# A change to a kernel

A Trainium2 kernel in raw Bass. Each change is traced through the code before it is run; then its result is given, and at the end why.

## The inputs

From the reference program:

~~~python
D_MODEL = 1024
BATCH = 1
SEQ = 512
DEPTH = 1
SSD_EXPAND = 2
SSD_D_INNER = SSD_EXPAND * D_MODEL
SSD_HEAD_DIM = 64
SSD_N_HEADS = SSD_D_INNER // SSD_HEAD_DIM
SSD_N_GROUPS = 4
SSD_HEADS_PER_GROUP = SSD_N_HEADS // SSD_N_GROUPS
SSD_D_STATE = 128
SSD_CONV_WIDTH = 4
SSD_CHUNK = 128
SSD_CONV_DIM = SSD_D_INNER + 2 * SSD_N_GROUPS * SSD_D_STATE
DT_MIN = 1e-3
DT_MAX = 1e-1
SC_WIDTH = D_MODEL
SC_CONV_WIDTH = 3
N_BRANCHES = 2
D_FF = 2816
FFN_CONV_WIDTH = 3
EPS = 1e-6
IN_SPLIT_SIZES = (SSD_D_INNER, SSD_CONV_DIM, SSD_N_HEADS,
                  SC_WIDTH, SC_WIDTH, SC_WIDTH, N_BRANCHES * D_MODEL)
D_IN_PROJ = sum(IN_SPLIT_SIZES)
HEAD_DIM = 64
MIX_WIDTH = D_MODEL
FOURIER_WIDTH = MIX_WIDTH // 2
ATTN_WIDTH = MIX_WIDTH - FOURIER_WIDTH
N_FOURIER_GROUPS = FOURIER_WIDTH // HEAD_DIM
N_SLOTS = ATTN_WIDTH // HEAD_DIM
DILATED_CONFIGS = ((128, 1), (512, 4), (2048, 16))
N_CFG = len(DILATED_CONFIGS)
N_ATTN_HEADS = N_SLOTS * N_CFG
NORM_EPS = 1e-6
def setup_inputs(seed=0):
    out = dict(first_inputs(seed))
    for name, value in second_inputs(seed + 1).items():
        if name != "x":
            out[name + "_2"] = value
    return out
def setup_inputs(seed=0):
    import zlib
    import numpy as np
    out = dict(_drawn_inputs(seed))
    spreads = {}
    factors = {'mix_post_g': 3.247,
     'ssd_conv_b': 8.0,
     'ssd_d': 4.335,
     'ssd_norm_g': 5.893,
     'ffn_pre_g': 2.853,
     'ffn_post_g': 3.795,
     'ffn_conv_b': 6.899,
     'norm_w_2': 6.819,
     'q_norm_w_2': 8.0,
     'k_norm_w_2': 8.0}
    for name, (base, spread) in spreads.items():
        noise = np.random.default_rng([zlib.crc32(name.encode()), seed]).standard_normal(out[name].shape)
        drawn = base * np.exp(spread * noise) if base else spread * noise
        out[name] = __import__('jax').numpy.asarray(drawn.astype(out[name].dtype))
    for name, factor in factors.items():
        out[name] = (out[name] * factor).astype(out[name].dtype)
    return out
~~~

## The kernel

This version passes the check below. Parts that the changes do not touch are left out, as marked.

~~~python
from contextlib import ExitStack
import numpy as np
import concourse.bass as bass
from concourse import mybir
ALU = mybir.AluOpType
ACT = mybir.ActivationFunctionType
AX = mybir.AxisListType
F32 = mybir.dt.float32
F32R = mybir.dt.float32r
P = 128
S = 512
NT = S // P
D = 1024
DB = D // P
KT = 8
UW = KT * P
EPS = 1e-6
SSD_HEADS, HEADS_G, GROUPS, HP, NSTATE = 32, 8, 4, 64, 128
# ... lines 19 to 31 left out
U_OUT = U_ATT + 4 * N_ATT
U_LAST = U_OUT + DB
UNITS = U_LAST + 1
R_UP = 1
R_ATT = R_UP + 2 * FF_PAIRS
E_GRP = 1
E_MIX = E_GRP + GROUPS * 6
E_UP = E_MIX + 3 * DB
# ... lines 40 to 45 stand in the diff
NORM_A, NORM_B = (0, 1, 2, 4), (3, 5, 6, 7)
OUT_TILES = (0, 1, 2, 4, 5, 6, 3)
_widths = [("ident", P), ("causal", P), ("head_ones", P), ("c", DB), ("ada_b", 48), ("g_pre", DB),
           ("g_post", DB), ("f_pre", DB), ("f_post", DB), ("nw2", DB), ("conv", 24 * 5), ("d_skip", 16),
           ("ssd_g", 16), ("sc_w", DB * 3), ("ffn_w", 2 * FF_PAIRS * 4), ("qk_w", 24), ("dt_bias", 1),
           ("a_log", SSD_HEADS)]
COL = {}
# ... lines 53 to 57 left out
def build(nc, arrays):
    with ExitStack() as ctx:
        KB = 1024
        names = set()
        def at(name, offset, shape, dt=F32):
            assert name not in names
            names.add(name)
            n = 4
            for s in shape[1:]:
                n *= s
            assert BASE + offset + n <= 229344, (name, offset, n)
            return nc.alloc_sbuf_tensor_at(name, shape, dt, offset=BASE + offset)
# ... lines 70 to 81 left out
        def sem(name):
            return ctx.enter_context(nc.semaphore(name))
# ... lines 84 to 87 left out
        ones = keep("ones", [P, P])
        eps = keep("eps", [P, 2])
        mod = keep("mod", [P, 48])
        coef = keep("coef", [P, 4, DB])
        small = keep("small", [P, 32])
        raw = keep("raw", [P, 4, UW])
        w_hi = keep("w_hi", [P, 2, UW], F32R)
        w_lo = keep("w_lo", [P, 2, UW], F32R)
        H_AT = keep.end()
        h_hi = keep("h_hi", [P, DB, S], F32R)
        h_lo = keep("h_lo", [P, DB, S], F32R)
        FREE = keep.end()
# ... lines 100 to 119 left out
        ada_raw = [at(f"ada_raw{i}", FREE + o, [P, S])
                   for i, o in enumerate((112 * KB, 114 * KB, 136 * KB + 256))]
        zs = at("zs", FREE + 116 * KB, [P, 4, S])
        ada_acc = at("ada_acc", FREE + 124 * KB, [P, D])
        g = area(FREE + 128 * KB + 128, FREE + 136 * KB + 256)
        scp = g("scp", [P, S])
        csb = g("csb", [P, S])
        scm = g("scm", [P, 2, P])
        bn = g("bn", [P, 2, P])
        dtN = g("dtN", [P, NT, SSD_HEADS])
# ... lines 130 to 141 stand in the diff
        sc_hi = g("sc_hi", [P, DB, S], F32R)
        sc_lo = g("sc_lo", [P, DB, S], F32R)
        gts = g("gts", [P, 2, 3, S])
        mixf = g("mixf", [P, 2, S])
        xr = at("xr", FREE, [P, NT, D])
        br = at("br", FREE + 16 * KB, [P, NT, D])
        hn = at("hn", FREE + 104 * KB, [P, 4, S])
        dgc = at("dgc", FREE + 116 * KB, [P, 2, D])
        GG_AT = FREE + 128 * KB + 128
        gg = at("gg", GG_AT, [P, 2, D])
        g = area(FREE + 16 * KB, GG_AT)
# ... lines 153 to 156 left out
        g = area(FREE, END)
# ... lines 158 to 160 left out
        bias = g("bias", [P, NT, 6 * P])
# ... lines 162 to 185 left out
        x_res = at("x_res", H_AT, [P, NT, D])
        ps = ctx.enter_context(nc.psum_tensor("ps", [P, 8, S], F32))
        acs_dram = nc.dram_tensor("acs_dram", (SSD_HEADS, S), F32, kind="Internal").ap()
        x2_dram = nc.dram_tensor("x2_dram", (P, NT, D), F32, kind="Internal").ap()
        raw_landed = [sem(f"raw_landed{i}") for i in range(4)]
        split_hi = sem("split_hi")
        split_done = sem("split_done")
        units_done = sem("units_done")
# ... lines 194 to 201 stand in the diff
        row_stats = sem("row_stats")
        row_scaled = sem("row_scaled")
        ada0_steps = sem("ada0_steps")
        mod0_sums = sem("mod0_sums")
# ... lines 206 to 212 stand in the diff
        dt_steps = sem("dt_steps")
        acs_stored = sem("acs_stored")
        dt_turned = sem("dt_turned")
        dt_tokens = sem("dt_tokens")
        ada_in = [sem(f"ada_in{i}") for i in range(3)]
        ada_steps = sem("ada_steps")
# ... lines 219 to 295 left out
        start_at_one = [group_root, chunk_steps, state_steps, mod_ready, gate_steps, biased,
                        pt_ready, decays, sc_steps, y_done, mix_steps, attended, ada_steps, units_done,
# ... lines 298 to 301 left out
        def col(name, i, n=1):
            return tab[:, bass.ds(COL[name] + i, n)]
        def blocks(t, i):
            return t[:, bass.ds(i, 1), :].rearrange("p o s -> p (o s)")
        def per_token(t, chunk, g):
            return t[:, chunk, bass.ds(HEADS_G * g, HEADS_G)].unsqueeze(2).broadcast_to([P, HEADS_G, HP])
        def by_head(t):
            return t.rearrange("p (h c) -> p h c", h=HEADS_G)
        def permuted(t):
            return t.rearrange("p (r i) -> p i r", r=NT)
        def natural(t):
# ... lines 313 to 318 stand in the diff
            return isinstance(p, int) and p == 0
        block = ctx.enter_context(nc.Block())
        @block.sync
        def _(sp):
            for signal in start_at_one:
# ... lines 324 to 344 stand in the diff
            ADA_BEHIND = (5, 5, 5, 6, 6, 7, 11, 11, 16, 16, 17, 18, 19, 20, 20, 21)
            with sp.Fori(1, GROUPS) as g:
                for l in range(5, 5 + N_GRP):
                    stream(U_NEXT + N_GRP * (g - 1) + l, (U_NEXT + l) % 4)
                    for n, behind in enumerate(ADA_BEHIND):
# ... lines 350 to 352 left out
            for l in range(5, N_MIX):
                stream(U_MIX + l, (U_MIX + l) % 4)
# ... lines 355 to 357 left out
            done = U_WO
            loops = (UNITS - done) // 4
            with sp.Fori(0, loops) as i:
                for s in range(4):
                    stream(done + 4 * i + s, (done + s) % 4)
            for u in range(done + 4 * loops, UNITS):
# ... lines 364 to 390 stand in the diff
                     stop=True, last=True, signal=None, each=None):
                if at_k == 0:
                    pe.wait_ge(split_done, u + 1)
                if free is not None:
                    pe.wait_ge(*free)
                for k in range(tiles):
                    if each is not None:
                        pe.wait_ge(each[0], each[1] + each[2] * k)
                    w = slice((at_k + k) * P, (at_k + k + 1) * P)
                    nc.tensor.matmul(ps[:, bank], w_hi[:, slot, w], x_hi[:, k0 + k],
                                     start=start and k == 0, stop=False)
                    nc.tensor.matmul(ps[:, bank], w_hi[:, slot, w], x_lo[:, k0 + k], start=False, stop=False)
                    mm = nc.tensor.matmul(ps[:, bank], w_lo[:, slot, w], x_hi[:, k0 + k],
                                          start=False, stop=stop and k == tiles - 1)
                if signal is not None:
                    mm.then_inc(signal, 1)
                elif last:
                    mm.then_inc(units_done, 1)
            def tiles(u, slot, bank, x_hi, x_lo, at_, of, ready=False, free=None, start=False, signal=None):
                if ready:
                    pe.wait_ge(split_done, u + 1)
# ... lines 412 to 420 left out
            def opening(units, results, x_hi, x_lo, sem_, first, step, free0, free1):
                for k in range(KT + 4):
                    if k < KT:
                        pe.wait_ge(sem_, first + step * k)
                    for n in range(2):
                        t = k - 4 * n
                        if not 0 <= t < KT:
                            continue
                        if t == 0:
                            pe.wait_ge(split_done, units[n] + 1)
                            pe.wait_ge(*(free0, free1)[n])
                        bank, slot, w = results[n] % 2, units[n] % 2, slice(t * P, (t + 1) * P)
                        nc.tensor.matmul(ps[:, bank], w_hi[:, slot, w], x_hi[:, t], start=(t == 0), stop=False,
                                         skip_group_check=True)
                        nc.tensor.matmul(ps[:, bank], w_hi[:, slot, w], x_lo[:, t], start=False, stop=False,
                                         skip_group_check=True)
                        mm = nc.tensor.matmul(ps[:, bank], w_lo[:, slot, w], x_hi[:, t], start=False,
                                              stop=(t == KT - 1), skip_group_check=True)
                        if t == KT - 1:
# ... lines 440 to 452 stand in the diff
                    pe.wait_ge(xn_ready, b - 3)
                for t in range(NT):
# ... lines 455 to 462 stand in the diff
                for c in range(NT):
                    mm = nc.tensor.transpose(ps[:, 5, c * SSD_HEADS:(c + 1) * SSD_HEADS],
                                             dtr[:, 0, c * P:(c + 1) * P], ident[0:SSD_HEADS, 0:SSD_HEADS])
                mm.then_inc(dt_turned, 1)
            def sum_dt():
# ... lines 468 to 480 left out
            def spread_roots(g):
                pe.wait_ge(gate_steps, 1 + 16 * g + 8)
                nc.tensor.matmul(ps[:, 4], ones[:], sct[:], start=True, stop=True).then_inc(group_sum, 1)
# ... lines 484 to 494 left out
            def group(g, first):
                def u_(s):
                    return U_GRP + s if first else U_NEXT + N_GRP * (g - 1) + s
                def conv(j):
                    bank = UNIT_BANKS[(j + 2) % 3 if first else j % 3]
                    if j >= 3:
                        free = (conv_taps, 18 * g + 3 * (j - 3) + 3)
                    elif first:
                        free = (None, (evacuated, 1), None)[j]
                    else:
                        free = ((evacuated, E_GRP + 6 * g), (sc_steps, 1 + 10 * g - 4), (sc_steps, 1 + 10 * g))[j]
                    unit(u_(j), (1 + j) % 2, bank, free)
# ... lines 507 to 523 left out
                def turn(c):
# ... lines 525 to 528 left out
                    cols = slice(c * P, (c + 1) * P)
# ... lines 530 to 541 left out
                def outputs(c):
# ... lines 543 to 546 left out
                    for h in range(HEADS_G):
                        rows, hc = slice(64 * (h % 2), 64 * (h % 2) + 64), slice(h * HP, (h + 1) * HP)
                        out = ps[rows, 6 - 4 * (c % 2), (h // 2) * P:(h // 2 + 1) * P]
                        mm = nc.tensor.matmul(out, xdt[:, c % 2, hc], dec[:, c % 3, h], start=(h < 2),
                                              stop=(c == 0), skip_group_check=True)
                        if c:
# ... lines 553 to 561 stand in the diff
                conv(2)
                if first:
                    sum_dt()
                else:
                    spread_roots(g - 1)
                conv(3)
                conv(4)
                conv(5)
# ... lines 570 to 631 left out
            def by_class(u, slot, x_hi, x_lo, opens=None):
                pe.wait_ge(split_done, u + 1)
# ... lines 634 to 637 left out
                mm.then_inc(units_done, 1)
# ... lines 639 to 646 left out
            def last_by_class(u, slots, operands, n):
                pe.wait_ge(split_done, u + 1)
                for m, r in ((0, 0), (0, 1), (0, 2), (1, 0), (1, 1), (0, 3), (1, 2), (1, 3)):
                    if (m, r) == (1, 0):
                        pe.wait_ge(split_done, u + 2)
                    mm = one_class(r, slots[m], *operands[m], False, m == 1)
                    if r == NT - 1:
                        mm.then_inc(units_done, 1)
# ... lines 655 to 687 left out
            pe.wait_ge(n1["lo"], DB)
# ... lines 689 to 816 left out
            def out_turn(n):
# ... lines 818 to 822 left out
                src = (ufT, sgf)[n % 2]
# ... lines 824 to 826 left out
            def out_tiles(n, last):
                u, bank = U_OUT + n, (R_ATT + n) % 2
# ... lines 829 to 858 left out
            pe.wait_ge(split_done, U_LAST + 1)
            pe.wait_ge(evacuated, E_OUT + 8)
            slot = U_LAST % 2
            for hv in range(2):
                w = slice(hv * S, (hv + 1) * S)
                for t in range(NT):
                    bank = 4 * hv + t
                    out, q = ps[:, bank], slice(t * P, (t + 1) * P)
                    if bank == 7:
                        pe.wait_ge(out_added, DB)
                    nc.tensor.matmul(out, yo_hi[:, 7, q], w_hi[:, slot, w], start=True, stop=False)
                    nc.tensor.matmul(out, yo_hi[:, 7, q], w_lo[:, slot, w], start=False, stop=False)
                    nc.tensor.matmul(out, yo_lo[:, 7, q], w_hi[:, slot, w], start=False,
                                     stop=True).then_inc(out_sums, 1)
        @block.scalar
        def _(act):
# ... lines 875 to 894 stand in the diff
            act.wait_ge(units_done, 1 + 1)
            A(dtr[:, 0], ps[0:SSD_HEADS, 0], ACT.Identity,
              bias=tab[0:SSD_HEADS, COL["dt_bias"]:COL["dt_bias"] + 1]).then_inc(evacuated, 1)
            def group(g, first):
                def load_abc(c):
# ... lines 900 to 903 left out
                    src = acs_dram[bass.ds(HEADS_G * g, HEADS_G), c * P:(c + 1) * P]
                    act.dma_start(abc[:, c % 3], src.unsqueeze(0).broadcast_to([P, HEADS_G, P])
                                  ).then_inc(abc_in[c % 3], 16)
                def out_of(s):
                    act.wait_ge(units_done, 1 + (U_GRP if first else U_NEXT + N_GRP * (g - 1)) + s + 1)
                def bias_in(j):
# ... lines 910 to 912 left out
                    bank = ps[:, UNIT_BANKS[(j + 2) % 3 if first else j % 3]]
                    A(cv[:, j % 2], bank, ACT.Identity, bias=col("conv", (6 * g + j) * 5 + 4),
                      scale=col("conv", (6 * g + j) * 5 + 3)).then_inc(conv_biased, 1)
# ... lines 916 to 921 left out
                def skips():
                    act.wait_ge(conv_out, 6 * g + 6)
                    act.wait_ge(gate_steps, 1 + 16 * g)
                    for b in range(4):
                        A(yg[:, b], xcT[:, b], ACT.Identity, scale=col("d_skip", 4 * g + b)).then_inc(skip_ready, 1)
                def z(b):
# ... lines 928 to 930 left out
                    A(zs[:, b], ps[:, UNIT_BANKS[(b + 2) % 3]], ACT.Silu).then_inc(evacuated, 1)
                def decay(c):
# ... lines 933 to 935 left out
                    for h in range(HEADS_G):
                        A(dec[:, c % 3, h], abc[:, c % 3, h], ACT.Relu,
                          bias=acsN[:, c, bass.ds(HEADS_G * g + h, 1)], scale=-1.0)
# ... lines 939 to 942 left out
                def sc_copy(q):
# ... lines 944 to 946 left out
                    A(csb[:], ps[:, UNIT_BANKS[0]], ACT.Copy).then_inc(evacuated, 1)
# ... lines 948 to 954 left out
                if first:
# ... lines 956 to 958 left out
                    A(dtw[:, 1], dtw[:, 1], ACT.Exp, scale=-1.0).then_inc(dt_act, 1)
# ... lines 960 to 1012 left out
            def roots(g):
                act.wait_ge(group_sum, 2 * g + 1)
                A(small[:, 8:12], ps[:, 4, 0:4], ACT.Sqrt, bias=eps[:, 0:1], scale=1.0 / S).then_inc(group_root, 1)
# ... lines 1016 to 1029 left out
            for i, part in enumerate(MIX_PARTS):
# ... lines 1031 to 1034 left out
                act.wait_ge(units_done, 1 + U_MIX + i + 1)
# ... lines 1036 to 1054 left out
            act.dma_start(xr[:], arrays["x_classes"]).then_inc(x2_in, 16)
            act.wait_ge(coef_ready, 3)
            A(small[:, 24:25], eps[:, 0:1], ACT.Sqrt)
            def norm(n, unit_no, then, scale, shift):
                def root(m, first, r):
                    act.wait_ge(n["squared"], m + 1)
                    A(small[:, first + 4 + r:first + 5 + r], small[:, first + r:first + 1 + r],
                      ACT.Sqrt, bias=eps[:, 0:1], scale=1.0 / D).then_inc(n["root"], 1)
                def product(r):
                    if r < NT - 1:
                        act.wait_ge(n["product"], r + 1)
                    else:
                        act.wait_ge(units_done, 1 + unit_no + 1)
                    A(halves(br[:, r]), banks_of(r), ACT.Square, accum_out=small[:, 8 + r:9 + r]).then_inc(n["squared"], 1)
                    root(NORM_A[r], 8, r)
                def residual(r):
                    act.wait_ge(n["added"], r + 1)
                    A(br[:, r], xr[:, r], ACT.Square, accum_out=small[:, 20 + r:21 + r]).then_inc(n["squared"], 1)
                    root(NORM_B[r], 20, r)
                def rows(r):
                    act.wait_ge(n["inverse"], NORM_B[r] + 1)
                    A(br[:, r], xr[:, r], ACT.Copy, scale=small[:, 28 + r:29 + r]).then_inc(n["rows_act"], 1)
# ... lines 1077 to 1086 left out
                def full(b):
                    act.wait_ge(n["turned"], b + 1)
                    if b >= 4:
                        act.wait_ge(n["lo"], b - 3)
                    A(hn[:, b % 4], ps[:, b], ACT.Identity, scale=scale(b), **shift(b)).then_inc(n["full_act"], 1)
                def hi(b):
                    act.wait_ge(n["full_dve" if b % 2 else "full_act"], b // 2 + 1)
                    A(h_hi[:, b], hn[:, b % 4], ACT.Copy).then_inc(n["hi"], 1)
# ... lines 1095 to 1103 left out
            def up_round(i):
                def tap_in(j):
                    act.wait_ge(units_done, 1 + U_UP + 4 * i + j + 1)
                    if not is_first(i):
                        act.wait_ge(ffn_steps, 4 * (i - 1) + 2 * (j // 2) + 1)
                    A(fcv[:, j], ps[:, j], ACT.Identity, bias=col("ffn_w", 16 * i + 4 * j + 3),
                      scale=col("ffn_w", 16 * i + 4 * j + 2)).then_inc(evacuated, 1)
# ... lines 1111 to 1113 left out
                def hi(p):
# ... lines 1115 to 1128 left out
            def loads():
                act.dma_start(wfb[:], arrays["w_fourier"]).then_inc(wf_in, 16)
                act.dma_start(dhd[:], arrays["dft_head"]).then_inc(wf_in, 16)
                act.dma_start(x2_dram, xr[:]).then_inc(x2_stored, 16)
                act.dma_start(dft[:], arrays["dft"]).then_inc(att_in, 16)
                act.dma_start(bias[:], arrays["dist"]).then_inc(att_in, 16)
# ... lines 1135 to 1140 left out
            def take(p, j):
                act.wait_ge(units_done, 1 + U_ATT + N_ATT * p + j + 1)
                bank = ps[:, (R_ATT + j) % 2]
                first = is_first(p)
                if j < 6:
# ... lines 1146 to 1151 left out
                    A(qsq_hi[:], bank, ACT.Square).then_inc(evacuated, 1)
                elif j < 9:
                    if not (first and j == 6):
                        act.wait_ge(v_turned, 3 * p + j - 6)
                    A(vT[:], bank, ACT.Copy).then_inc(evacuated, 1)
                elif j == 9:
                    if not first:
                        act.wait_ge(fv_done, 2 * p)
                    A(ufT[:], bank, ACT.Copy).then_inc(evacuated, 1)
                elif j == 10:
                    if not first:
                        act.wait_ge(yf_steps, 4 * p - 1)
                    A(sgf[:], bank, ACT.Silu).then_inc(evacuated, 1)
                else:
                    if not first:
                        act.wait_ge(gate_moved, p)
                    A(sga_next[:], bank, ACT.Silu).then_inc(evacuated, 1)
                if 1 <= j <= 6:
# ... lines 1170 to 1173 left out
                    A(qrt[:, m % 3], ps[:, 7], ACT.Sqrt, bias=eps[:, 1:2] if m < 3 else eps[:, 0:1],
                      scale=1.0 if m < 3 else 1.0 / HP).then_inc(qk_root, 1)
# ... lines 1176 to 1201 left out
            def scale_bias(r):
                A(bias[:, r], bias[:, r], ACT.Copy, scale=0.25).then_inc(bias_scaled, 1)
# ... lines 1204 to 1212 left out
            act.wait_ge(n2["lo"], DB)
# ... lines 1214 to 1237 left out
            act.wait_ge(units_done, 1 + U_OUT)
            for hv in range(2):
                cols = slice(hv * S, (hv + 1) * S)
                act.dma_start(x_res[:, :, cols], x2_dram[:, :, cols]).then_inc(x_res_in[hv], 16)
            def take_out(n):
                act.wait_ge(units_done, 1 + U_OUT + n + 1)
# ... lines 1244 to 1262 left out
            out = arrays["out"].rearrange("(i r) d -> i r d", r=NT)
            for hv in range(2):
                for t in range(NT):
                    cols = slice(hv * S, (hv + 1) * S)
                    act.wait_ge(out_steps, 4 * hv + t + 1)
                    act.dma_start(out[:, t, cols], x_res[:, t, cols]).then_inc(out_stored, 16)
            act.wait_ge(out_stored, 16 * 8)
        @block.vector
        def _(dve):
            V = nc.vector
            TT, STT, TS = V.tensor_tensor, V.scalar_tensor_tensor, V.tensor_scalar
# ... lines 1274 to 1314 stand in the diff
                n_dt[0] += 1
                dve.wait_ge(dt_steps, n_dt[0])
            def dt_chain():
                e, z, dt = dtw[:, 1], dtw[:, 4], dtN[:].rearrange("p c h -> p (c h)")
                dve.wait_ge(dt_act, 2)
                dt_step(TS(dtw[:, 2], ps[:, 5, 0:P], 0.0, None, ALU.max))
                dve.wait_ge(dt_act, 3)
                dt_step(TS(dtw[:, 3], e, 2.0, None, ALU.add))
                dt_step(V.reciprocal(dtw[:, 4], dtw[:, 3]))
                dt_step(TT(dtw[:, 3], e, dtw[:, 4], ALU.mult))
                dt_step(TT(z, dtw[:, 3], dtw[:, 3], ALU.mult))
                dt_step(TS(dtw[:, 5], z, 1.0 / 15, None, ALU.mult))
                for k in (13, 11, 9, 7, 5, 3):
                    dt_step(STT(dtw[:, 5], dtw[:, 5], 1.0 / k, z, ALU.add, ALU.mult))
                dt_step(STT(dtw[:, 6], dtw[:, 5], 1.0, dtw[:, 3], ALU.add, ALU.mult))
# ... lines 1330 to 1336 left out
            def ada_piece(a, n):
# ... lines 1338 to 1340 left out
                if k == 0:
                    dve.wait_ge(mod_sums, 1 + a)
                    TS(part, ada_raw[n % 3][:], w, None, ALU.mult).then_inc(ada_steps, 1)
                else:
                    dve.wait_ge(ada_steps, 1 + 16 * a + n - 1)
                    STT(part, ada_raw[n % 3][:], w, part, ALU.mult, ALU.add).then_inc(ada_steps, 1)
# ... lines 1347 to 1349 left out
            def take_mod(a):
                dve.wait_ge(mod_sums, 1 + a + 1)
                TT(mod[:, bass.ds(16 + 8 * a, 8)], ps[:, 7, 0:8], col("ada_b", 16 + 8 * a, 8),
                   ALU.add).then_inc(mod_ready, 1)
            def invert_roots(g):
                dve.wait_ge(group_root, 1 + g + 1)
                V.reciprocal(small[:, 12:16], small[:, 8:12]).then_inc(gate_steps, 1)
                dve.wait_ge(gate_steps, 1 + 16 * g + 7)
                TT(sct[:].rearrange("p (c t) -> p c t", c=NT), ident.unsqueeze(1).broadcast_to([P, NT, P]),
                   small[:, 12:16].unsqueeze(2).broadcast_to([P, NT, P]), ALU.mult).then_inc(gate_steps, 1)
# ... lines 1360 to 1364 left out
            def y_los(g, bs):
                for b in bs:
                    dve.wait_ge(y_hi_ready, 4 * g + b + 1)
                    TT(y_lo[:, b], yg[:, b], y_hi[:, b].bitcast(F32), ALU.subtract).then_inc(gate_steps, 1)
            def add_projected(g, n, unit_no, bank):
                if n % 2 == 0:
                    dve.wait_ge(half_done, 4 * g + n // 2 + 1)
                else:
                    dve.wait_ge(units_done, 1 + unit_no + 1)
                TT(ssd_acc[:, n], ssd_acc[:, n], ps[:, bank], ALU.add).then_inc(acc_steps, 1)
            def short_out(g, q, unit_no):
                dve.wait_ge(sc_steps, 1 + 10 * g + 5 * q + 4)
                dve.wait_ge(units_done, 1 + unit_no + 1)
                TT(blocks(ysc, 2 * g + q), blocks(ysc, 2 * g + q), ps[:, UNIT_BANKS[2]], ALU.mult).then_inc(sc_steps, 1)
            def group(g, first):
# ... lines 1380 to 1382 left out
                def taps(j):
                    dve.wait_ge(conv_biased, 6 * g + j + 1)
                    bank = UNIT_BANKS[(j + 2) % 3 if first else j % 3]
                    for k in range(3):
# ... lines 1387 to 1389 left out
                        STT(cv[:, j % 2, late:S], ps[:, bank, 0:S - late], col("conv", (6 * g + j) * 5 + k),
                            cv[:, j % 2, late:S], ALU.mult, ALU.add).then_inc(conv_taps, 1)
                def add_y_half(n):
                    add_projected(g - 1, n, u_(6 + n // 2), UNIT_BANKS[n % 3])
                def inputs(c):
                    dve.wait_ge(chunk_inputs, 4 * g + c + 1)
                    dve.wait_ge(y_done, 1 + 4 * g + max(c - 1, 0))
                    TT(scm[:, c % 2], ps[:, 5, 0:P], causal, ALU.mult).then_inc(chunk_steps, 1)
# ... lines 1398 to 1412 left out
                def state(c):
# ... lines 1414 to 1424 left out
                    TT(hst[:, new], hst[:, new], ps[:, 7], ALU.add).then_inc(state_steps, 1)
                def add_y(c):
# ... lines 1427 to 1429 left out
                    TT(y, y, ps[:, 6 - 4 * (c % 2)].rearrange("p (b l) -> p b l", b=4), ALU.add).then_inc(gate_steps, 1)
                def gate():
                    dve.wait_ge(gate_steps, 1 + 16 * g + 4)
                    dve.wait_ge(evacuated, E_GRP + 6 * g + 4)
                    TT(yg[:], yg[:], zs[:], ALU.mult).then_inc(gate_steps, 1)
                def sum_squares():
                    dve.wait_ge(y_squared, g + 1)
                    V.tensor_reduce(sct[:], xcT[:].rearrange("p b t -> p t b"), AX.X, ALU.add).then_inc(gate_steps, 1)
                def short_conv(q):
                    dve.wait_ge(evacuated, E_GRP + 6 * g + 4 + q + 1)
                    dve.wait_ge(units_done, 1 + u_(at_sc + 3 * q + 1) + 1)
                    TT(scp[:], csb[:], ps[:, UNIT_BANKS[1]], ALU.mult).then_inc(sc_steps, 1)
                    for k in (2, 1, 0):
# ... lines 1443 to 1445 left out
                        if k == 2:
                            TS(y, u, w, None, ALU.mult).then_inc(sc_steps, 1)
                        else:
                            STT(y, u, w, y, ALU.mult, ALU.add).then_inc(sc_steps, 1)
# ... lines 1450 to 1535 left out
            TT(coef[:, 1], mod[:, 16:24], col("g_post", 0, DB), ALU.mult).then_inc(coef_ready, 1)
            STT(coef[:, 2], mod[:, 32:40], 1.0, col("f_pre", 0, DB), ALU.add, ALU.mult).then_inc(coef_ready, 1)
            def sc_los(q):
                dve.wait_ge(sc_hi_ready, q + 1)
                TT(sc_lo[:, 4 * q:4 * q + 4], ysc[:, 4 * q:4 * q + 4], sc_hi[:, 4 * q:4 * q + 4].bitcast(F32),
                   ALU.subtract).then_inc(sc_lo_ready, 1)
            def gain_diag(m):
                TT(dgc[:, m].rearrange("p (b c) -> p b c", b=DB), ident.unsqueeze(1).broadcast_to([P, DB, P]),
                   coef[:, 2 * m + 1].unsqueeze(2).broadcast_to([P, DB, P]), ALU.mult).then_inc(gg_diag, 1)
            def mix(j):
                at_ = 4 * j
                dve.wait_ge(evacuated, E_MIX + [p for p in MIX_PARTS if p != LAST_Y].index((j, 2)) + 1)
                TT(gts[:, j % 2, 2], gts[:, j % 2, 2], gts[:, j % 2, 1], ALU.mult).then_inc(mix_steps, 1)
                dve.wait_ge(acc_steps, 8 * last + j + 1)
                TT(gts[:, j % 2, 0], gts[:, j % 2, 0], ssd_acc[:, j], ALU.mult).then_inc(mix_steps, 1)
                dve.wait_ge(mix_steps, 1 + at_ + 2)
                TT(mixf[:, j % 2], gts[:, j % 2, 0], gts[:, j % 2, 2], ALU.add).then_inc(mix_steps, 1)
                dve.wait_ge(mix_hi_ready, j + 1)
                TT(permuted(mix_lo[:, j]), natural(mixf[:, j % 2]), permuted(mix_hi[:, j]).bitcast(F32),
                   ALU.subtract).then_inc(mix_steps, 1)
# ... lines 1556 to 1574 left out
            TT(coef[:, 3], mod[:, 40:48], col("f_post", 0, DB), ALU.mult).then_inc(coef_ready, 1)
# ... lines 1576 to 1579 left out
            def norm(n, m, scale, shift):
                def inverse(k, first, r):
                    dve.wait_ge(n["root"], k + 1)
                    V.reciprocal(small[:, first + r:first + 1 + r],
                                 small[:, first - 4 + r:first - 3 + r]).then_inc(n["inverse"], 1)
                def rows(r):
                    dve.wait_ge(n["inverse"], NORM_B[r] + 1)
                    TS(br[:, r], xr[:, r], small[:, 28 + r:29 + r], None, ALU.mult).then_inc(n["rows"], 1)
                for r in range(NT):
# ... lines 1589 to 1595 left out
                    TT(xr[:, r], xr[:, r], br[:, r], ALU.add).then_inc(n["added"], 1)
# ... lines 1597 to 1601 left out
                def full(b):
                    dve.wait_ge(n["turned"], b + 1)
                    if b >= 4:
                        dve.wait_ge(n["lo"], b - 3)
                    TS(hn[:, b % 4], ps[:, b], scale(b), shift(b), ALU.mult,
                       *((ALU.add,) if shift(b) is not None else ())).then_inc(n["full_dve"], 1)
                def lo(b):
                    dve.wait_ge(n["hi"], b + 1)
                    TT(h_lo[:, b], hn[:, b % 4], h_hi[:, b].bitcast(F32), ALU.subtract).then_inc(n["lo"], 1)
# ... lines 1611 to 1620 left out
            def up_round(i):
                for p in range(2):
                    for j in (2 * p, 2 * p + 1):
                        dve.wait_ge(evacuated, E_UP + 4 * i + j + 1)
                        for k in range(2):
# ... lines 1626 to 1628 left out
                            STT(fcv[:, j, late:S], ps[:, j, 0:S - late], col("ffn_w", 16 * i + 4 * j + k),
                                fcv[:, j, late:S], ALU.mult, ALU.add).then_inc(ffn_taps, 1)
                    dve.wait_ge(ffn_taps, 8 * i + 4 * p + 4)
                    dve.wait_ge(ffn_silu, 2 * i + p + 1)
                    TT(af[:, p], fcv[:, 2 * p], fcv[:, 2 * p + 1], ALU.mult).then_inc(ffn_steps, 1)
                    dve.wait_ge(act_hi_ready, 2 * i + p + 1)
                    TT(permuted(blocks(act_lo, 2 * i + p)), natural(af[:, p]),
                       permuted(blocks(act_hi, 2 * i + p)).bitcast(F32), ALU.subtract).then_inc(ffn_steps, 1)
# ... lines 1637 to 1646 left out
            def split_squares(p, j):
# ... lines 1648 to 1650 left out
                TT(qsq_lo[:], qsq[:], qsq_hi[:].bitcast(F32), ALU.subtract).then_inc(qsq_split, 1)
# ... lines 1652 to 1659 left out
            def split_y(source, gate, y, steps, hi_ready, pair, at_block):
                TT(y[:], source, gate, ALU.mult).then_inc(steps, 1)
                dve.wait_ge(hi_ready, pair + 1)
                TT(blocks(yo_lo, at_block), y[:], blocks(yo_hi, at_block).bitcast(F32),
                   ALU.subtract).then_inc(steps, 1)
# ... lines 1665 to 1680 left out
            def add_bias(a, r, h):
# ... lines 1682 to 1685 left out
                V.tensor_tensor_reduce(
                    pr[:, h], ps[:, 2 + 2 * h:4 + 2 * h].rearrange("p b w -> p (b w)")[:, 0:6 * P], bias[:, r],
                    (-1.0, -0.5)[h], 3e38, ALU.add, ALU.min, stat[:, h, 0:1]).then_inc(biased, 1)
            def normalise(a, r, h):
# ... lines 1690 to 1693 left out
                TS(pr[:, h], pr[:, h], stat[:, h, 2:3], None, ALU.mult).then_inc(normed, 1)
# ... lines 1695 to 1700 left out
            TS(doubled, doubled, 2.0, None, ALU.mult).then_inc(head_doubled, 1)
# ... lines 1702 to 1730 left out
            def add_block(n):
# ... lines 1732 to 1734 left out
                TT(x, x, ps[:, 7].rearrange("p (r c) -> p r c", r=NT), ALU.add).then_inc(out_added, 1)
# ... lines 1736 to 1745 left out
            for m in range(8):
# ... lines 1747 to 1749 left out
                TT(x, x, ps[:, m], ALU.add).then_inc(out_steps, 1)
def lay_out(i):
# ... lines 1752 to 1800 left out
    stream = np.stack([u.reshape(P, UW) for u in units])
# ... lines 1802 to 1828 left out
    dft = np.stack([np.cos(early), np.sin(early)]).reshape(2, NT, P, S // 2).transpose(2, 0, 1, 3)
    ch = 2 * np.pi * (np.outer(np.arange(HP), np.arange(HP)) % HP) / HP
    scale = 1 / np.sqrt(S * HP)
    dft_head = np.stack([np.kron(np.eye(2), m) for m in (np.cos(ch) * scale, -np.sin(ch) * scale)], 1)
# ... lines 1833 to 1837 left out
        dist[:, r, :S] = np.where(far <= 64, -far, MASKED)
        dist[:, r, S:S + P] = np.where(near <= 64, -4.0 * near, MASKED)
        dist[:, r, S + P:] = np.where(near % 4 == 0, -4.0 * near, MASKED)
    wfo = zero((P, 4, P), np.float32)
    wfo[:HP, :, :HP] = f["w_fourier_2"][0::2].transpose(1, 0, 2)
    wfo[HP:, :, HP:] = f["w_fourier_2"][1::2].transpose(1, 0, 2)
# ... lines 1844 to 1850 stand in the diff
        "dft": dft.astype(np.float32),
        "dft_head": dft_head.astype(np.float32),
        "dist": dist.reshape(P, -1).astype(np.float32),
        "w_fourier": wfo,
    }
def kernel(**inputs):
    import concourse.bacc as bacc
    from concourse.bass_utils import run_bass_kernel_spmd
    arrays = {k: np.ascontiguousarray(v) for k, v in lay_out(inputs).items()}
    nc = bacc.Bacc("TRN2", target_bir_lowering=False, num_devices=1)
    a = {k: nc.dram_tensor(k, v.shape, F32, kind="ExternalInput").ap() for k, v in arrays.items()}
    a["out"] = nc.dram_tensor("out", (S, D), F32, kind="ExternalOutput").ap()
    build(nc, a)
    r = run_bass_kernel_spmd(nc, [arrays], core_ids=[0])
    return r.results[0]["out"].reshape(1, S, D)
~~~

## The check

Each version is built for the chip and then run in the instruction-level simulator with its race detector on. The run must end, and the outputs must be finite and agree with the reference within bounds. A version can fail by a data race, a semaphore race, a deadlock, NaN or inf, wrong values, a read of memory that it has not written, or a refusal by the build. The simulator fills memory that was never written with NaN and refuses most reads of bytes that still belong to an earlier tile.

## Change 1, to the kernel above

~~~diff
--- before.py
+++ after.py
@@ -40,6 +40,7 @@
 E_ATT = E_UP + 2 * FF_PAIRS
 E_OUT = E_ATT + 4 * N_ATT
 UNIT_BANKS = (0, 1, 3)
+ON_PE = 2
 LAST_Y = "y"
 MIX_PARTS = ([(0, 0), (0, 1), (1, 0), (1, 1), (0, 2), (1, 2)] + [LAST_Y] * 4 +
              [(j, m) for j in range(2, DB) for m in range(3)])
@@ -130,12 +131,14 @@
         acsN = g("acsN", [P, NT, SSD_HEADS])
         eld = g("eld", [P, NT, HEADS_G])
         g = area(FREE + 32 * KB, FREE + 112 * KB)
+        xn = g("xn", [P, DB, S])
         x_tok = g("x_tok", [P, NT, D])
-        ada0 = g("ada0", [P, 8, D])
-        acc0 = g("acc0", [P, 2, D])
-        xn = g("xn", [P, DB, S])
-        hf = at("hf", FREE + 4 * KB, [P, 2, S])
-        junk = at("junk", FREE, [P, D])
+        ada0 = g("ada0", [P, 4, KT, 2 * P])
+        acc0 = g("acc0", [P, 2, 2 * P])
+        junk = g("junk", [P, D])
+        hf = g("hf", [P, 2, S])
+        sx_hi = at("sx_hi", FREE + 112 * KB, [P, 2, UW], F32R)
+        sx_lo = at("sx_lo", FREE + 120 * KB, [P, 2, UW], F32R)
         g = area(FREE + 32 * KB, END)
         mix_hi = g("mix_hi", [P, DB, S], F32R)
         mix_lo = g("mix_lo", [P, DB, S], F32R)
@@ -194,8 +197,8 @@
         half_done = sem("half_done")
         evacuated = sem("evacuated")
         tab_in = sem("tab_in")
-        x_in = sem("x_in")
-        ada0_in = [sem(f"ada0_in{i}") for i in range(8)]
+        x_in = [sem(f"x_in{i}") for i in range(NT)]
+        ada0_in = [sem(f"ada0_in{i}") for i in range(4)]
         setup = sem("setup")
         acc_cleared = sem("acc_cleared")
         cact_ready = sem("cact_ready")
@@ -206,7 +209,6 @@
         mod0_ready = sem("mod0_ready")
         x_turned = sem("x_turned")
         xn_ready = sem("xn_ready")
-        hf_ready = sem("hf_ready")
         h_hi_ready = sem("h_hi_ready")
         h_lo_ready = sem("h_lo_ready")
         dt_act = sem("dt_act")
@@ -313,6 +315,8 @@
             return t.rearrange("p (i r) -> p i r", r=NT)
         def halves(t):
             return t.rearrange("p (h s) -> p h s", h=2)
+        def weights(slot):
+            return w_hi[:, slot], w_lo[:, slot]
         def banks_of(r):
             return ps[:, 2 * r:2 * r + 2]
         def is_first(p):
@@ -324,21 +328,29 @@
                 sp.sem_inc(signal, 1)
             sp.sem_inc(bias_scaled, NT)
             sp.dma_start(tab[:], arrays["table"]).then_inc(tab_in, 16)
-            sp.dma_start(x_tok[:], arrays["x"]).then_inc(x_in, 16)
-            for k in range(8):
-                sp.dma_start(ada0[:, k], arrays["ada"][k]).then_inc(ada0_in[k], 16)
-            for k in range(8):
-                sp.wait_ge(ada0_steps, k + 1)
-                sp.dma_start(ada0[:, k], arrays["ada"][8 + k]).then_inc(ada0_in[k], 16)
-            for u in range(4):
-                sp.dma_start(raw[:, u], arrays["stream"][u]).then_inc(raw_landed[u], 16)
+            for t in range(NT):
+                sp.dma_start(x_tok[:, t], arrays["x"][:, t]).then_inc(x_in[t], 16)
+            def load_first(b):
+                if b >= 4:
+                    sp.wait_ge(mod0_sums, b - 3)
+                sp.dma_start(ada0[:, b % 4], arrays["ada_first"][b]).then_inc(ada0_in[b % 4], 16)
+            def first_units(us):
+                for u in us:
+                    sp.dma_start(raw[:, u], arrays["stream"][u]).then_inc(raw_landed[u], 16)
+            first_units((0,))
+            load_first(0)
+            load_first(1)
+            first_units((1,))
+            for b in range(2, DB):
+                load_first(b)
+            first_units((2, 3))
             def stream(u, slot):
                 sp.wait_ge(split_done, u - 3)
                 src = arrays["stream"][bass.ds(u, 1)].rearrange("u p w -> (u p) w")
                 sp.dma_start(raw[:, slot], src).then_inc(raw_landed[slot], 16)
             def load_ada(a, n):
                 sp.wait_ge(ada_steps, 1 + 16 * a + max(n - 2, 0))
-                src = arrays["ada"][bass.ds(16 + 8 * a + n // 2, 1)].rearrange("m p w -> (m p) w")
+                src = arrays["ada"][bass.ds(8 * a + n // 2, 1)].rearrange("m p w -> (m p) w")
                 sp.dma_start(ada_raw[n % 3][:], src[:, n % 2 * S:(n % 2 + 1) * S]).then_inc(ada_in[n % 3], 16)
             for u in range(4, U_NEXT + 5):
                 stream(u, u % 4)
@@ -364,27 +376,24 @@
                 stream(u, u % 4)
         @block.gpsimd
         def _(pool):
-            def split(u, raw_slot, slot, landed):
+            def split(u, raw_slot, landed, hi, lo):
                 pool.wait_ge(raw_landed[raw_slot], landed)
                 for hv in range(2):
                     w = slice(hv * S, (hv + 1) * S)
-                    ins = nc.gpsimd.tensor_scalar(w_hi[:, slot, w], raw[:, raw_slot, w], 1.0, 1.0, ALU.mult,
-                                                  ALU.mult).then_inc(split_hi, 1)
+                    nc.gpsimd.tensor_scalar(hi[:, w], raw[:, raw_slot, w], 1.0, 1.0, ALU.mult,
+                                            ALU.mult).then_inc(split_hi, 1)
                 for hv in range(2):
                     w = slice(hv * S, (hv + 1) * S)
                     pool.wait_ge(split_hi, 2 * u + hv + 1)
-                    ins = nc.gpsimd.tensor_tensor(w_lo[:, slot, w], raw[:, raw_slot, w],
-                                                  w_hi[:, slot, w].bitcast(F32), ALU.subtract)
+                    ins = nc.gpsimd.tensor_tensor(lo[:, w], raw[:, raw_slot, w], hi[:, w].bitcast(F32),
+                                                  ALU.subtract)
                 ins.then_inc(split_done, 1)
-            pool.wait_ge(setup, 1)
-            split(0, 0, 0, 16)
-            split(1, 1, 1, 16)
-            pool.wait_ge(row_stats, 4)
-            pool.wait_ge(h_lo_ready, DB)
             nc.gpsimd.memset(ssd_acc[:], 0.0).then_inc(acc_cleared, 1)
-            for u in range(2, UNITS):
+            for u in range(4):
+                split(u, u, 16, *((sx_hi[:, u], sx_lo[:, u]) if u < 2 else weights(u % 2)))
+            for u in range(4, UNITS):
                 pool.wait_ge(units_done, 1 + u - 1)
-                split(u, u % 4, u % 2, 16 * (u // 4 + 1))
+                split(u, u % 4, 16 * (u // 4 + 1), *weights(u % 2))
         @block.tensor
         def _(pe):
             def unit(u, slot, bank, free=None, x_hi=h_hi, x_lo=h_lo, k0=0, tiles=KT, at_k=0, start=True,
@@ -440,13 +449,6 @@
                             mm.then_inc(units_done, 1)
             pe.wait_ge(tab_in, 16)
             pe.wait_ge(setup, 1)
-            def mod_sum(m):
-                pe.wait_ge(ada0_steps, 8 * (m + 1))
-                for b in range(DB):
-                    mm = nc.tensor.matmul(ps[:, 2, 8 * m + b:8 * m + b + 1], acc0[:, m, b * P:(b + 1) * P],
-                                          ones[:, 0:1], start=True, stop=True)
-                mm.then_inc(mod0_sums, 1)
-            mod_sum(0)
             pe.wait_ge(row_scaled, 4)
             for b in range(DB):
                 if b >= 4:
@@ -455,8 +457,41 @@
                     mm = nc.tensor.transpose(ps[:, 4 + b % 4, t * P:(t + 1) * P], x_tok[:, t, b * P:(b + 1) * P],
                                              ident)
                 mm.then_inc(x_turned, 1)
-            mod_sum(1)
-            unit(0, 0, 0, each=(h_lo_ready, 1, 1))
+            def mod_sum(b):
+                pe.wait_ge(ada0_in[b % 4], 16 * (b // 4 + 1))
+                pe.wait_ge(cact_ready, 1)
+                if b >= 2:
+                    pe.wait_ge(mod0_ready, 2 * b - 3)
+                for m in range(2):
+                    out, cols = ps[:, 2 - b % 2, 2 * b + m:2 * b + m + 1], slice(m * P, (m + 1) * P)
+                    for k in range(KT - ON_PE, KT):
+                        nc.tensor.matmul(out, ada0[:, b % 4, k, cols], small[:, k:k + 1], start=(k == KT - ON_PE),
+                                         stop=False, skip_group_check=True)
+                    if m == 0:
+                        pe.wait_ge(ada0_steps, (KT - ON_PE) * (b + 1))
+                    mm = nc.tensor.matmul(out, acc0[:, b % 2, cols], ones[:, 0:1], start=False, stop=True,
+                                          skip_group_check=True)
+                mm.then_inc(mod0_sums, 1)
+            def first_tiles(k):
+                pe.wait_ge(h_lo_ready, k + 1)
+                for u, bank in ((0, 0), (1, UNIT_BANKS[2])):
+                    if k == 0:
+                        pe.wait_ge(split_done, u + 1)
+                    w = slice(k * P, (k + 1) * P)
+                    nc.tensor.matmul(ps[:, bank], sx_hi[:, u, w], h_hi[:, k], start=(k == 0), stop=False,
+                                     skip_group_check=True)
+                    nc.tensor.matmul(ps[:, bank], sx_hi[:, u, w], h_lo[:, k], start=False, stop=False,
+                                     skip_group_check=True)
+                    mm = nc.tensor.matmul(ps[:, bank], sx_lo[:, u, w], h_hi[:, k], start=False, stop=(k == KT - 1),
+                                          skip_group_check=True)
+                    if k == KT - 1:
+                        mm.then_inc(units_done, 1)
+            for b in range(DB):
+                mod_sum(b)
+                if b >= 2:
+                    first_tiles(b - 2)
+            first_tiles(DB - 2)
+            first_tiles(DB - 1)
             def turn_dt():
                 pe.wait_ge(evacuated, 1)
                 pe.wait_ge(xn_ready, DB)
@@ -553,9 +588,10 @@
                             mm = nc.tensor.matmul(out, hst[:, c % 2, hc], abc[:, c % 3, h], start=False,
                                                   stop=True, skip_group_check=True)
                     mm.then_inc(y_done, 1)
-                conv(0)
                 if first:
                     turn_dt()
+                else:
+                    conv(0)
                 conv(1)
                 if not first:
                     column_sums(g - 1)
@@ -875,20 +911,24 @@
             A = nc.scalar.activation
             act.wait_ge(tab_in, 16)
             A(small[:, 0:8], col("c", 0, DB), ACT.Silu).then_inc(cact_ready, 1)
-            act.wait_ge(x_in, 16)
+            act.wait_ge(setup, 3)
+            A(small[:, 20:21], eps[:, 0:1], ACT.Sqrt)
             for t in range(NT):
+                act.wait_ge(x_in[t], 16)
                 if t:
                     act.wait_ge(row_stats, t)
                 A(junk[:], x_tok[:, t], ACT.Square, accum_out=small[:, 8 + t:9 + t]).then_inc(row_stats, 1)
             act.wait_ge(row_stats, 4)
-            act.wait_ge(setup, 3)
             A(small[:, 12:16], small[:, 8:12], ACT.Sqrt, bias=eps[:, 0:1], scale=1.0 / D).then_inc(row_stats, 1)
             for b in range(DB):
                 act.wait_ge(x_turned, b + 1)
                 A(xn[:, b], ps[:, 4 + b % 4], ACT.Copy).then_inc(xn_ready, 1)
-            act.wait_ge(mod0_ready, 2)
             act.wait_ge(xn_ready, DB)
             for b in range(DB):
+                act.wait_ge(mod0_ready, 2 * b + 2)
+                if b >= 2:
+                    act.wait_ge(h_lo_ready, b - 1)
+                A(hf[:, b % 2], xn[:, b], ACT.Identity, bias=mod[:, b:b + 1], scale=coef[:, 0, b:b + 1])
                 A(h_hi[:, b], xn[:, b], ACT.Identity, bias=mod[:, b:b + 1],
                   scale=coef[:, 0, b:b + 1]).then_inc(h_hi_ready, 1)
             A(dtw[:, 7, 0:SSD_HEADS], col("a_log", 0, SSD_HEADS), ACT.Exp).then_inc(dt_act, 1)
@@ -1274,41 +1314,42 @@
             V.memset(ones[:], 1.0).then_inc(setup, 1)
             V.memset(eps[:, 0:1], EPS).then_inc(setup, 1)
             V.memset(eps[:, 1:2], HP * EPS).then_inc(setup, 1)
-            def ada_start(m):
-                for k in range(8):
-                    n = 8 * m + k
-                    dve.wait_ge(ada0_in[k], 16 * (m + 1))
+            def ada_start(b):
+                n = (KT - ON_PE) * b
+                dve.wait_ge(ada0_in[b % 4], 16 * (b // 4 + 1))
+                if b >= 2:
+                    dve.wait_ge(mod0_sums, b - 1)
+                for k in range(KT - ON_PE):
                     if k == 0:
-                        TS(acc0[:, m], ada0[:, k], small[:, k:k + 1], None, ALU.mult).then_inc(ada0_steps, 1)
+                        TS(acc0[:, b % 2], ada0[:, b % 4, k], small[:, k:k + 1], None, ALU.mult).then_inc(ada0_steps, 1)
                     else:
-                        dve.wait_ge(ada0_steps, n)
-                        STT(acc0[:, m], ada0[:, k], small[:, k:k + 1], acc0[:, m], ALU.mult,
+                        dve.wait_ge(ada0_steps, n + k)
+                        STT(acc0[:, b % 2], ada0[:, b % 4, k], small[:, k:k + 1], acc0[:, b % 2], ALU.mult,
                             ALU.add).then_inc(ada0_steps, 1)
+            def take_first_mod(b):
+                by_part = "p (m b) -> p m b"
+                dve.wait_ge(mod0_sums, b + 1)
+                TT(mod[:, 0:16].rearrange(by_part, m=2)[:, :, b], ps[:, 2 - b % 2, 2 * b:2 * b + 2],
+                   col("ada_b", 0, 16).rearrange(by_part, m=2)[:, :, b], ALU.add).then_inc(mod0_ready, 1)
+                dve.wait_ge(mod0_ready, 2 * b + 1)
+                STT(coef[:, 0, b:b + 1], mod[:, 8 + b:9 + b], 1.0, col("g_pre", b, 1), ALU.add,
+                    ALU.mult).then_inc(mod0_ready, 1)
+            def first_lo(b):
+                dve.wait_ge(h_hi_ready, b + 1)
+                TT(h_lo[:, b], hf[:, b % 2], h_hi[:, b].bitcast(F32), ALU.subtract).then_inc(h_lo_ready, 1)
             dve.wait_ge(cact_ready, 1)
-            ada_start(0)
             dve.wait_ge(row_stats, 5)
             V.reciprocal(small[:, 16:20], small[:, 12:16]).then_inc(setup, 1)
             dve.wait_ge(setup, 4)
             for t in range(NT):
                 TS(x_tok[:, t], x_tok[:, t], small[:, 16 + t:17 + t], None, ALU.mult).then_inc(row_scaled, 1)
-            ada_start(1)
-            dve.wait_ge(mod0_sums, 2)
-            TT(mod[:, 0:16], ps[:, 2, 0:16], col("ada_b", 0, 16), ALU.add).then_inc(mod0_ready, 1)
-            dve.wait_ge(mod0_ready, 1)
-            STT(coef[:, 0], mod[:, 8:16], 1.0, col("g_pre", 0, DB), ALU.add, ALU.mult).then_inc(mod0_ready, 1)
-            dve.wait_ge(mod0_ready, 2)
-            dve.wait_ge(xn_ready, DB)
-            for b in range(DB + 1):
+            for b in range(DB + 2):
                 if b < DB:
-                    if b >= 2:
-                        dve.wait_ge(h_lo_ready, b - 1)
-                    TS(hf[:, b % 2], xn[:, b], coef[:, 0, b:b + 1], mod[:, b:b + 1], ALU.mult,
-                       ALU.add).then_inc(hf_ready, 1)
-                if b:
-                    dve.wait_ge(hf_ready, b)
-                    dve.wait_ge(h_hi_ready, b)
-                    TT(h_lo[:, b - 1], hf[:, (b - 1) % 2], h_hi[:, b - 1].bitcast(F32),
-                       ALU.subtract).then_inc(h_lo_ready, 1)
+                    ada_start(b)
+                if 1 <= b <= DB:
+                    take_first_mod(b - 1)
+                if b >= 2:
+                    first_lo(b - 2)
             n_dt = [0]
             def dt_step(ins):
                 ins.then_inc(dt_steps, 1)
@@ -1844,7 +1885,8 @@
     dist *= 0.5
     return {
         "stream": stream,
-        "ada": f["ada_w"][0].reshape(8, P, 6, D).transpose(2, 0, 1, 3).reshape(48, P, D),
+        "ada_first": f["ada_w"][0].reshape(KT, P, 6, DB, P)[:, :, :2].transpose(3, 1, 0, 2, 4).reshape(DB, P, KT, 2 * P),
+        "ada": f["ada_w"][0].reshape(KT, P, 6, D)[:, :, 2:].transpose(2, 0, 1, 3).reshape(4 * KT, P, D),
         "table": table,
         "x": f["x"][0].reshape(NT, P, D).transpose(1, 0, 2),
         "x_classes": f["x"][0].reshape(P, NT, D),
~~~

### Trace

**Step 1. The hunks in order.**
- Constants: `ON_PE = 2`.
- SBUF: `xn, x_tok, ada0, acc0, junk, hf` laid afresh from FREE+32 KB; `sx_hi`, `sx_lo` at FREE+112 and +120 KB.
- Semaphores: `x_in` becomes four, `ada0_in` goes from eight to four, `hf_ready` goes.
- Helper `weights(slot)`.
- SP: x by token tile; eight `ada_first` blocks in four slots; raw unit 0 before them, unit 1 after the second, units 2 and 3 after the last; `load_ada` index loses 16.
- Pool: `split` takes its destinations; units 0 and 1 go to `sx_*`; the memset goes first; guards dropped.
- PE: new `mod_sum(b)` in banks 2 and 1; `first_tiles` in banks 0 and 3; `conv(0)` skipped in the first group.
- ACT: early Sqrt into `small[:, 20]`; it writes `hf`.
- DVE: blockwise `ada_start`, `take_first_mod`, `first_lo`.
- Host: `ada_first`, and `ada` cut to 32 rows.

**Step 2. Space and aliases.** The area holds 16+16+32+2+4+4 = 74 KB of 80, so `xn` is 32–48, `x_tok` 48–64, `ada0` 64–96, `acc0` 96–98, `junk` 98–102, `hf` 102–106 KB. `sx_*` covers 112–128 KB, over `ada_raw0`, `ada_raw1`, `zs`, `ada_acc`. Can a later owner write before units 0 and 1 are read? `load_ada` comes on SP after `for u in range(4, U_NEXT + 5)`. There `stream(8)` waits `split_done` 5, so split(4), which waits `units_done` 4: the initial one plus units 0, 1, 2. `zs` follows a later unit's `units_done`; `ada_acc` follows `ada_in`. The `sx_*` reads are over by then.

**Step 3. Dropped Pool guards.** The guards `row_stats, 4` and `h_lo_ready, DB` kept the memset of `ssd_acc` off `junk` at FREE and `hf` at FREE+4 KB. Both have moved above 98 KB. The exact place of `ssd_acc` is left out, but the removed guards match those addresses. `setup, 1` guarded nothing that `split` reads, since it uses immediates and `raw`.

**Step 4. Weight slots.** Splits 2 and 3 write slots 0 and 1 with no units wait; nothing used those slots before. Split 4 overwrites slot 0 after `units_done` 4, so unit 2 (slot 0) has finished. Split 5 waits 5, so unit 3 is done. `split_hi` waits remain 2u+1 and 2u+2; `split_done` rises once per unit.

**Step 5. ada0 slots.** Loads 0 to 3 are free. Load 4 waits `mod0_sums` 1, the end of `mod_sum(0)`, which itself waited `ada0_steps` 6, so both DVE and PE are finished with slot 0. Load 7 waits 4. Readers wait `ada0_in[b % 4]` 16, then 32 for b ≥ 4. The second load cannot start before the first value is consumed.

**Step 6. acc0.** For b=0, steps are 1..6, with STT k waiting k. For b=2, n=12: the first write of `acc0[:,0]` waits `mod0_sums` 1, so PE has read block 0; then it waits 13 to 17. For b=7, n=42, PE waits 48. The tally agrees.

**Step 7. PSUM.** `mod_sum(0)` writes bank 2, columns 0 and 1; `mod_sum(1)` bank 1, columns 2 and 3. `mod_sum(2)` waits `mod0_ready` 1, the increment of the TT that read bank 2. For b=7 the wait is 11, the TT of b=5. DVE reads the other bank meanwhile. Does the start of m=1 destroy m=0? The Trainium skill's PSUM page states that the first matmul clears bits over the bank, not data, and m=0 has already finished. `first_tiles` keeps one group each in banks 0 and 3, untouched by `mod_sum`; transposes and `xn` use 4–7. Does `conv(2)` collide in bank 1 with its `free` of None? PE passed `h_lo_ready` 8 in `first_tiles(7)`, which follows `take_first_mod(7)` on DVE. It is ordered.

**Step 8. Deadlock walk.** PE does the transposes first; these need ACT's row sums and `xn`, none of which needs `mod_sum`. DVE: b=0 starts ada 0; b=1 starts ada 1 and takes mod 0; b=2 starts ada 2 (`mod0_sums` 1), takes mod 1 (2), then lo 0. PE at b=2 runs `mod_sum(2)`, then `first_tiles(0)` waits `h_lo_ready` 1 and `split_done` 2. Units 0 and 1 are issued by SP before any blocked load. ACT's block 0 waits `mod0_ready` 2, block 2 waits 6 and `h_lo_ready` 1. Middle, b=5: DVE takes mod 4 after `mod_sum(4)`, then lo 3; PE's `first_tiles(3)` waits 4. End: DVE b=8 takes mod 7 and does lo 6; b=9 does lo 7. PE's last two wait 7 and 8. No cycle appears.

**Step 9. hf and h_hi.** `A(hf...)` has no increment; `A(h_hi...)` after it has. DVE waits `h_hi_ready` b+1. ScalarE is a strict FIFO by the Trainium skill's PSUM page, and an engine-attached increment fires on completion; two such writes on one engine retire in order, as far as that carries. Reuse of `hf[b % 2]` waits `h_lo_ready` b-1, the reader of b-2. `mod` and `coef` columns are covered by 2b+2.

**Step 10. Early dtw write.** Right after block 7 ACT writes `dtw[:, 7]`, while DVE may still read `hf[:, 1]` at 104–106 KB. The address of `dtw` is left out. The old code issued that write while DVE could read `xn` at 88–104 KB, which that address must avoid; 104–106 KB stays unproved. `ada0` and `acc0` are finished, since `mod0_ready` 16 has passed.

**Step 11. Unit 1 and the first group.** PE increments `units_done` for unit 0, then unit 1. ACT's `dtr` waits 2, `conv(0)`'s bias reads `UNIT_BANKS[2]` = bank 3, where unit 1 landed. `conv(1)` writes bank 0 after `evacuated` 1. `turn_dt` waits the same, so dropping `conv(0)` loses nothing.

**Step 12. Values and operands.** `ada_first` has axes (b, p, k, m, q); matmul column m·P+q gives mod m·8+b, which matches the strided `mod[:, 0:16]` view, [P, 2] on all three operands. k=0..5 are summed by DVE and reduced with `ones`; 6 and 7 by PE against `small[:, k]`. `ada` now begins at part 2, matching `8 * a + n // 2`. Two-input DVE operands start at partition 0, and one PSUM input per TT is legal. The early Sqrt waits `setup` 3, so `eps` is written; column 20 is free until the norms.

**Step 13. Weighing.** No printed line yields a fault. The riskiest new access is `sx_*` over `ada_raw`, `zs` and `ada_acc`, closed for `ada_raw` and `ada_acc` by `pool.wait_ge(units_done, 1 + u - 1)` through SP's `split_done` waits, and for `zs` by a later unit's `units_done`. The remaining doubt is the unseen address of `dtw` against `hf`, a possible race. The forecast is a pass.

Verdict before the run: it passes the check (chance of passing: 83 in 100).

### Result

The version passed the check. It also gave the right result on a Trainium2 chip.

## Why change 1 passed

A near version failed with a data race:

~~~text
PsumBankConflict: PSUM bank conflict (core 0): DVE READ(ps) and the earlier PE WRITE(ps) both use PSUM bank 2, partitions 0-31, and nothing orders them: the earlier instruction is PE instruction #46 and engine DVE is only synchronized with PE instructions through #38.
Prior Instruction I-2618 :  PE Matmult out=[dt.float32@ps_set+1028:[[4096, 128], [1, 1]]] in=[dt.float32@small_54_set+7:[[32, 128], [1, 1]], dt.float32@ada0_91_set+5888:[[8192, 128], [1, 128]]] start_tensor_calc=False stop_tensor_calc=False tile_size=(128, 128) tile_position=(0, 0) 
[cut]
~~~

From that version to this one:

~~~diff
--- before.py
+++ after.py
@@ -210,5 +210,4 @@
         x_turned = sem("x_turned")
         xn_ready = sem("xn_ready")
-        hf_ready = sem("hf_ready")
         h_hi_ready = sem("h_hi_ready")
         h_lo_ready = sem("h_lo_ready")
@@ -462,6 +461,8 @@
                 pe.wait_ge(ada0_in[b % 4], 16 * (b // 4 + 1))
                 pe.wait_ge(cact_ready, 1)
+                if b >= 2:
+                    pe.wait_ge(mod0_ready, 2 * b - 3)
                 for m in range(2):
-                    out, cols = ps[:, 2, 2 * b + m:2 * b + m + 1], slice(m * P, (m + 1) * P)
+                    out, cols = ps[:, 2 - b % 2, 2 * b + m:2 * b + m + 1], slice(m * P, (m + 1) * P)
                     for k in range(KT - ON_PE, KT):
                         nc.tensor.matmul(out, ada0[:, b % 4, k, cols], small[:, k:k + 1], start=(k == KT - ON_PE),
@@ -1329,5 +1330,5 @@
                 by_part = "p (m b) -> p m b"
                 dve.wait_ge(mod0_sums, b + 1)
-                TT(mod[:, 0:16].rearrange(by_part, m=2)[:, :, b], ps[:, 2, 2 * b:2 * b + 2],
+                TT(mod[:, 0:16].rearrange(by_part, m=2)[:, :, b], ps[:, 2 - b % 2, 2 * b:2 * b + 2],
                    col("ada_b", 0, 16).rearrange(by_part, m=2)[:, :, b], ALU.add).then_inc(mod0_ready, 1)
                 dve.wait_ge(mod0_ready, 2 * b + 1)
~~~

The likeliest break is PSUM traffic in `mod_sum`. While DVE's `take_first_mod` reads one block's two sums, PE is already multiplying the next blocks. Two lines keep them apart. `out, cols = ps[:, 2 - b % 2, ...]` puts neighbouring blocks in banks 2 and 1. `pe.wait_ge(mod0_ready, 2 * b - 3)` holds block b until the TT of block b-2, which reads the same bank, has finished: 1 for b=2, 3 for b=3, 11 for b=7.

The near version kept every block in bank 2 and had no such wait. Its message fits that. Offset 1028 is 2·512+4, so bank 2, column 4: b=2, m=0. `small` +7 and `ada0` +5888 (4096+1792) give k=7. With 32 transposes and six matmuls per block, counted from 1, #38 ends `mod_sum(0)` and #46 is the second matmul of `mod_sum(2)`. The unnamed read is therefore likely `take_first_mod(0)`, which waits only `mod0_sums` 1.

Different columns do not help. The message states the rule as bank and partitions, and the PSUM skill page agrees: two engines on one bank and quadrant collide at any address. Either line alone, not run, would leave a pair: the wait without alternation leaves block b-1's read against block b, alternation without the wait leaves block 0's read against block 2's first matmuls (from block 3 on, the `h_lo_ready` wait in the preceding `first_tiles` already comes after the TT of block b-2 on DVE).

The trace in hindsight. The forecast was right. Step 7 decided it: it took `mod_sum(2)` waiting `mod0_ready` 1, the TT that read bank 2, and b=7 waiting 11, the TT of b=5; both recount correctly. Step 13 ranked `sx_*` riskiest, while the near version broke at the banks of step 7. Step 2 (the later writers of `zs` and `ada_acc`), step 3 (`ssd_acc`) and step 10 (`dtw`) rested on left-out lines. The pass shows no race there in the simulator, including the doubt over `dtw` against `hf`. It leaves the `dtw` address itself unprinted.

To carry over. When a one-shot PSUM reduction is split into blocks that one engine reads while PE computes later ones, check the bank of each block rather than its columns, and check that PE's reuse of a bank waits for the increment of the instruction that read it, or of a later compute instruction of that engine.
